# A change to a kernel

A Trainium2 kernel in raw Bass. Each change is traced through the code before it is run; then its result is given, and at the end why.

## The inputs

From the reference program:

~~~python
D_MODEL = 1024
BATCH = 1
SEQ = 128
DEPTH = 2
DEC_BATCH = 1
DEC_SEQ = 512
PAST_LEN = 128
GRID_W = 64
POOL_WINDOWS = (2, 4, 8, 16)
POOL_GROUPS = 4
POOL_GC = 128
POOL_WIDTH = POOL_GROUPS * POOL_GC
NA_HEADS = 8
NA_HEAD_DIM = 64
NA_WIDTH = NA_HEADS * NA_HEAD_DIM
NA_WIN_ROWS = 8
NA_WIN_COLS = 16
MLA_HEADS = 8
MLA_NOPE_DIM = 64
MLA_ROPE_DIM = 32
MLA_V_DIM = 64
MLA_QK_DIM = MLA_NOPE_DIM + MLA_ROPE_DIM
MLA_Q_LORA = 384
MLA_KV_LORA = 256
MLA_WIDTH = MLA_HEADS * MLA_V_DIM
N_BRANCHES = 3
BRANCH_WIDTH = 512
IN_SPLIT_SIZES = (POOL_WIDTH, NA_WIDTH, NA_WIDTH, NA_WIDTH, MLA_Q_LORA, MLA_KV_LORA, MLA_ROPE_DIM, N_BRANCHES * D_MODEL)
IN_COLS = POOL_WIDTH + 3 * NA_WIDTH + MLA_Q_LORA + MLA_KV_LORA + MLA_ROPE_DIM + N_BRANCHES * D_MODEL
N_GROUPS = 4
EXPERTS_PER_GROUP = 4
N_EXPERTS = N_GROUPS * EXPERTS_PER_GROUP
TOP_K = 2
EXPERT_FF = 256
ROPE_BASE = 10000.0
EPS = 1e-6
Q_BLOCK = 128
NEG_INF = -1e30
kernel_name = 'hybrid_diffusion_prefix_step'
~~~

The reference program's inputs, by name, type and shape:

~~~text
x_prompt: float32 [1, 128, 1024]
x_sample: float32 [1, 512, 1024]
cache_na_k: float32 [1, 2, 128, 8, 64]
cache_na_v: float32 [1, 2, 128, 8, 64]
cache_mla_ckv: float32 [1, 2, 128, 256]
cache_mla_kpe: float32 [1, 2, 128, 32]
c: float32 [1, 1024]
c_ctx: float32 [1024]
w_mod: float32 [2, 1024, 6144]
b_mod: float32 [2, 6144]
g_pre_mix: float32 [2, 1024]
g_post_mix: float32 [2, 1024]
g_pre_ffn: float32 [2, 1024]
g_post_ffn: float32 [2, 1024]
w_in: float32 [2, 1024, 5792]
w_pool: float32 [2, 4, 128, 128]
pool_scale: float32 [2, 512]
na_rpb: float32 [2, 8, 15, 31]
mla_q_norm: float32 [2, 384]
mla_w_uq: float32 [2, 384, 768]
mla_kv_norm: float32 [2, 256]
mla_w_ukv: float32 [2, 256, 1024]
w_branch: float32 [2, 3, 512, 1024]
w_out: float32 [2, 1024, 1024]
w_group_router: float32 [2, 1024, 4]
w_expert_router: float32 [2, 1024, 16]
w_exp_gate: float32 [2, 16, 1024, 256]
w_exp_up: float32 [2, 16, 1024, 256]
w_exp_down: float32 [2, 16, 256, 1024]
~~~

## The kernel

This version passes the check below. Parts that the changes do not touch are left out, as marked.

~~~python
import concourse.bass as bass
from concourse import mybir
from contextlib import ExitStack
F32 = mybir.dt.float32
F32R = mybir.dt.float32r
U32 = mybir.dt.uint32
ALU = mybir.AluOpType
ACT = mybir.ActivationFunctionType
AX_X = mybir.AxisListType.X
ds = bass.ds
P = 128
D = 1024
KD = D // P
N_CTX, N_LAT = 128, 512
T = N_CTX + N_LAT
TT = T // P
N_CACHE = 128
KEYS = T + N_CACHE
KT = KEYS // P
DEPTH = 2
# ... lines 21 to 23 left out
NH, HD = 8, 64
NM = NH * HD // P
RD = 32
QKD = HD + RD
QL, KVL = 384, 256
QT, KVT = QL // P, KVL // P
LOW = QL + KVL + RD
MOD = 6 * D
NMOD = MOD // 512
EPS = 1e-6
NG, EG = 4, 4
NE = NG * EG
FF = 256
FT = FF // P
DR = 14
POOL_W = (2, 4, 8, 16)
PADT = 8 + N_CTX + 16 + N_LAT + 8
C_AT, L_AT = 8, 8 + N_CTX + 16
BLOCK = P
NB = (2 * T + NE * (BLOCK - 1)) // BLOCK
NB += NB % 2
# ... lines 45 to 48 left out
NSLOT = 3
SLOT = 4096
# ... lines 51 to 54 left out
CONST_COLS = [("ident", P), ("tri", P), ("ones", P), ("mask", GW), ("rope", N_LAT), ("cos", 4 * RD), ("sin", 4 * RD),
              ("rev", TT * EG), ("tok", TT), ("blk", NB), ("first", NB + 1), ("behind", P),
              ("edge", 4 * 16)]
MODS = [(j, 0) for j in range(4, NMOD)] + [(j, 1) for j in range(4)]
N_NA, N_ML, N_IN = 2, 4, 6
# ... lines 60 to 63 left out
def mod_before(n):
    return n - 1 if n < N_IN else n - 2 if n >= N_IN + 2 else None
def plan_jobs():
    jobs = [("xt", t) for t in range(TT)]
# ... lines 68 to 97 left out
def plan_chunks():
# ... lines 99 to 102 left out
    chunks += mods(0, N_NA) + [(("ukv",), ("kn", NH - 1)), (("uq",), ("qm", NH - 1))] + mods(N_NA, N_IN)
# ... lines 104 to 106 left out
    chunks += [(("out", 0), ("y", TT - 1)), (("out", 1), ("y", TT - 1))] + mods(N_IN, NMOD)
    return chunks
def bass_hybrid_step(nc, x0, k_cache_t, v_cache, ckv_cache_t, kpe_cache_t, c_t, mod_aux, w_mod, w_in, w_pool,
                     pool_scale, rpb_rows, q_norm, kv_norm, w_uq, w_ukv, w_branch, w_out, w_router,
                     w_gate, w_up, w_down, consts, zeros,
                     x_res, o_nk_t, o_nv, o_ckv_t, o_kpe):
# ... lines 113 to 117 left out
    with ExitStack() as ctx:
        sems = []
        def sem(name):
            s = ctx.enter_context(nc.semaphore(name))
            sems.append(s)
            return s
        def sb(name, shape, dt=F32):
            return ctx.enter_context(nc.sbuf_tensor(name, shape, dt))
        def twins(name, n):
            with nc.sbuf_tensor(name + "_r", [P, n], F32R) as as_r:
                pass
            return sb(name, [P, n]), as_r
        ring = sb("ring", [P, NSLOT * SLOT])
        hT = sb("hT", [P, KD * T])
        ysT, ysT_r = twins("ysT", 2 * NM * T)
        NQ_W, T_W, NK_W, NV_W = NM * T, NH * DR * GW, NM * KEYS, KT * 512
        R1_W = NQ_W + T_W + NK_W + NV_W
        r1, r1_r = twins("r1", R1_W)
        PART = KD * 256
        mid, mid_r = twins("mid", 4 * PART)
        LOW_W = QT * T + KVT * KEYS
        assert LOW_W + KEYS + 2 * LOW + 4 * T <= 4 * PART
        u_sb = sb("u_sb", [P, NM * PADT])
# ... lines 141 to 146 left out
        def view(buf, at, n, **kw):
            v = buf[:, at:at + n]
            if kw:
                (name, size), = kw.items()
                v = v.rearrange(f"p ({name} z) -> p {name} z", **{name: size})
            return v
        low_t = view(mid, 0, LOW_W)
        kpeT = view(mid, LOW_W, KEYS)
        low_tm = view(mid, LOW_W + KEYS, 2 * LOW)
        pp = view(mid, LOW_W + KEYS + 2 * LOW, 4 * T)
        w_high = [view(mid_r, 2 * i * PART, PART, k=KD) for i in range(2)]
# ... lines 158 to 167 stand in the diff
        tb = view(r1, NQ_W, T_W, h=NH)
        nkT = view(r1, NQ_W + T_W, NK_W, m=NM)
        nv = view(r1, NQ_W + T_W + NK_W, NV_W, t=KT)
        qT = view(r1, 0, NH * T, h=NH)
        kT = view(r1, NH * T, NH * KEYS, h=NH)
        vm = view(r1, NH * T + NH * KEYS, KT * 512, t=KT)
        assert NH * T + NH * KEYS + KT * 512 <= R1_W
# ... lines 175 to 177 left out
        probs = [view(pp, 0, T), view(pp, T, T), view(low_tm, 0, T)]
        probT = [view(pp, 2 * T, T), view(pp, 3 * T, T)]
        c_probs, c_probT = view(pp, 0, NH * P, h=NH), view(pp, 2 * T, NH * P, h=NH)
        yT = [None, view(ysT, 0, NM * T, m=NM), view(ysT, NM * T, NM * T, m=NM)]
        u_pad = view(u_sb, 0, NM * PADT, m=NM)
        sum_a = view(ysT, NM * T, PADT)
        sum_b = view(ysT, NM * T + PADT, PADT)
        mergedT = view(hT, 0, KD * T, k=KD)
        yT[0] = view(r1, 2 * KD * T, NM * T, m=NM)
        sig = view(r1, (2 * KD + NM) * T, 2 * T, a=2)
        prod = view(r1, (2 * KD + NM + 2) * T, 2 * T, a=2)
        x2 = view(r1, KD * T, TT * D, t=TT)
        gb1 = view(u_sb, 0, 2 * D, a=2)
        bc2 = view(r1, 0, 4 * D, a=4)
        yb = view(pp, 0, 2 * D, a=2)
        h2 = view(ysT, 0, TT * D, t=TT)
        h2T = view(low_t, 0, 2 * D, a=2)
        squares = view(r1, 4 * D, D)
        tail = (2 * KD + NM + 4) * T
        st_ml = view(r1, NH * T + NH * KEYS + KT * 512, 512)
        assert NH * T + NH * KEYS + KT * 512 + 512 + 1024 <= R1_W and tail + 512 <= R1_W
        aux_na, aux_ml = view(ysT, NM * T + 2 * PADT, 1024), view(r1, R1_W - 1024, 1024)
        st_in = view(low_tm, T, 512)
        aux = [aux_na] * N_NA + [aux_ml] * (N_IN - N_NA) + [view(low_tm, 0, 1024), view(low_t, 2 * D, 1024)] * 3
# ... lines 202 to 216 stand in the diff
        where = {}
        for name, n in CONST_COLS:
            where[name] = (at, at + n)
# ... lines 220 to 227 left out
        sm_at = [0]
        def sm(n):
            a = sm_at[0]
# ... lines 231 to 237 stand in the diff
        c_max, c_sum, c_inv = sm(NH), sm(NH), sm(NH)
        negms = [negm] + [sm(1) for _ in range(2)]
        rsums = [rsum[:, i:i + 1] for i in range(3)]
        cvraw = sm(2 * KD)
        LG = NG + NE
        lg = sm(TT * LG).rearrange("p (t n) -> p t n", t=TT)
        def smt(n):
            return sm(TT * n).rearrange("p (t n) -> p t n", t=TT)
# ... lines 246 to 249 left out
        both = sm(2 * TT).rearrange("p (i n) -> p i n", n=1)
        slot1, slot2 = both[:, 0:TT, :], both[:, TT:2 * TT, :]
        place = sm(2 * TT).rearrange("p (i n) -> p i n", n=1)
        reached = view(pp, 512, 2 * TT * (NB + 1), i=2 * TT)
        in_block = view(pp, 1024, 2 * TT * NB, i=2 * TT)
        at_place = view(low_t, 0, 2 * TT * P, i=2 * TT)
        elm, big = smt(4), smt(1)
        rot = sm(RD)
        swapped = view(low_tm, T, N_LAT)
        n_e, blocks, blk_end, blk_start = sm(NE), sm(NE), sm(NE), sm(NE)
        bexp, npair_f, halves = sm(NB), sm(1), sm(NB // 2)
        bcmp = view(pp, 0, NB * NE, a=NB)
        slot_ids = ids[:, 0:2 * TT]
        blk_ids = ids[:, 16:16 + NB]
        pair_count = ids[:, 16 + NB:17 + NB]
        src_id = [ids[:, 60:61], ids[:, 61:62]]
        src_ids = sb("src_ids", [P, NB], U32)[:, :]
        pair = [ctx.enter_context(nc.psum_tensor(f"pair{i}", [P, 1024], F32)) for i in range(NPAIR)]
        opair = ctx.enter_context(nc.psum_tensor("opair", [P, 1024], F32))
        MID = 512 - T // 2
# ... lines 270 to 296 stand in the diff
        caches_out, kpe_out = sem("caches_out"), sem("kpe_out")
        q_ready = sem("q_ready")
        c_shifted, c_exped, c_scaled = sem("c_shifted"), sem("c_exped"), sem("c_scaled")
        biased, exped, scaled, pv_done, o_freed = (sem(n) for n in ("biased", "exped", "scaled", "pv_done", "o_freed"))
        merged, x2_in, gb_in, bc2_in = sem("merged"), sem("x2_in"), sem("gb_in"), sem("bc2_in")
        x2_new, h2_ready, h2_stored = sem("x2_new"), sem("h2_ready"), sem("h2_stored")
        routed_a, routed_b, chosen, slots_ready, marks_ready, blocks_ready = (
            sem(n) for n in ("routed_a", "routed_b", "chosen", "slots_ready", "marks_ready", "blocks_ready"))
        id_ready, ran_on = sem("id_ready"), sem("ran_on")
        xg_in = [sem(f"xg_in{i}") for i in range(2)]
        picked = [sem(f"picked{i}") for i in range(TT)]
        up_in = [sem(f"up_in{i}") for i in range(2)]
        down_in = [sem(f"down_in{i}") for i in range(2)]
        t_filled, t_freed, h_filled, sil_ready, hid_ready, y_filled, y_read = (
            sem(n) for n in ("t_filled", "t_freed", "h_filled", "sil_ready", "hid_ready", "y_filled", "y_read"))
# ... lines 312 to 318 stand in the diff
                eng.wait_ge(freed[PAIR_OF[key]], USE_OF[key] - 1)
            return pair[PAIR_OF[key]]
        def await_job(eng, key):
# ... lines 322 to 325 left out
        def half_source(eng, i):
            key, a, _ = HALVES[i]
            eng.wait_ge(landed[SLOT_OF[key]], 16 * FILL_OF[key])
            return view(ring, SLOT_OF[key] * SLOT, SLOT, k=KD)[:, :, a * 256:(a + 1) * 256]
        def await_mod_stored(eng, n):
            eng.wait_ge(mod_stored[n % 2], 16 * (n // 2 + 1))
        block = ctx.enter_context(nc.Block())
        @block.sync
        def _(sp):
            sp.dma_start(cst[:, :], consts).then_inc(consts_in, 16)
            sp.dma_start(cvraw, c_t).then_inc(cv_in, 16)
# ... lines 337 to 343 stand in the diff
                for g in range(2):
                    for i, c0 in enumerate((D, 0)):
                        sp.dma_start(bc1[g][:, i, :], mod_rows[g:g + 1, c0:c0 + D].partition_broadcast(P)).then_inc(signal, 16)
            sp.wait_ge(pro_stored, 16)
            load_rows(pro_bc_in)
            with sp.Fori(0, DEPTH) as L:
                def src(key):
                    kind = key[0]
                    wl = w_in[ds(L, 1)].rearrange("a (k p) n -> p (a k) n", p=P)
                    if kind == "mod":
                        j, ahead = MODS[key[1]]
                        w = w_mod[ds((L + ahead) % DEPTH, 1)].rearrange("a (k p) n -> p (a k) n", p=P)
# ... lines 356 to 362 left out
                    if kind == "ukv":
                        return w_ukv[ds(L, 1)].rearrange("a (k p) n -> p (a k) n", p=P)
                    if kind == "uq":
                        return w_uq[ds(L, 1)].rearrange("a (k p) n -> p (a k) n", p=P)
                    if kind == "gate":
                        c0 = G_AT + key[2] * D + key[1] * 512
                        return wl[:, :, c0:c0 + 512]
                    if kind == "branch":
                        w = w_branch[ds(L, 1)].rearrange("a n (k p) d -> p (a n k) d", p=P)
# ... lines 372 to 377 stand in the diff
                        n = stored[0]
                        j = MODS[n][0]
# ... lines 380 to 386 stand in the diff
                        if last_reader is None:
                            sp.wait_ge(parts_ready, HALF_OF[(before, 1)] + 1)
# ... lines 389 to 391 left out
                            store_mods(before[1])
                    s = src(key)
# ... lines 394 to 399 stand in the diff
                        if mod_before(n) is not None:
                            store_mods(mod_before(n))
# ... lines 402 to 405 left out
                        if n == N_IN:
                            store_mods(n - 1)
                            await_mod_stored(sp, n - 1)
                            await_job(sp, ("gate", KD - 1, 2))
                        sp.dma_start(aux[n][0:2], mod_aux[ds((L + ahead) % DEPTH, 1)][:, j:j + 1].rearrange("a b r n -> (a b r) n"))\
                            .then_inc(aux_in[n % 2], 16)
                sp.wait_ge(blocks_ready, 1)
                n_pairs = sp.value_load(pair_count[0:1], min_val=1, max_val=NB // 2)
                await_job(sp, ("mod", NMOD - 2))
                with sp.Fori(0, n_pairs) as it:
                    for s in range(2):
                        if s:
                            await_job(sp, ("mod", NMOD - 1))
                        e = sp.value_load(blk_ids[0:1, ds(it * 2 + s, 1)], min_val=0, max_val=NE - 1)
                        sp.wait_ge(h_filled, it * 2 + (s + 1))
                        for w, at_ in ((w_gate, 0), (w_up, 2048)):
                            sp.dma_start(w13[s][:, at_:at_ + 2048].rearrange("p (k f) -> p k f", k=KD),
                                         w[ds(L * NE + e, 1)].rearrange("a (k p) f -> p (a k) f", p=P)).then_inc(up_in[s], 16)
                        sp.wait_ge(y_filled, it * 2 + (s + 1))
                        sp.dma_start(w2s[s].rearrange("p (k f) -> p k f", k=FT),
                                     w_down[ds(L * NE + e, 1)].rearrange("a (k p) f -> p (a k) f", p=P)).then_inc(down_in[s], 16)
# ... lines 427 to 432 stand in the diff
                        sp.wait_ge(added, t + 1)
# ... lines 434 to 451 stand in the diff
                steps = [0]
                def chain(ins):
# ... lines 454 to 461 stand in the diff
                act.dma_start(view(wpool_sb, 0, NM * P, g=NM), layer(w_pool).rearrange("a g c d -> c (a g) d")).then_inc(small_in, 16)
                act.dma_start(view(router_sb, 0, KD * LG, k=KD), layer(w_router).rearrange("a (k p) n -> p (a k) n", p=P)).then_inc(small_in, 16)
                def split_high(i):
                    if i >= 2:
# ... lines 466 to 477 stand in the diff
                act.dma_start(nkT[:, :, T:KEYS], layer(k_cache_t).rearrange("a (m p) t -> p (a m) t", p=P)).then_inc(caches_in, 16)
                act.dma_start(nv[:, KT - 1, :], layer(v_cache).rearrange("a p n -> p (a n)")).then_inc(caches_in, 16)
                for t in range(TT):
                    ps = await_job(act, ("xt", t))
                    nc.scalar.copy(h_high[:, t, :], ps[:, :]).then_inc(h_high_ready, 1)
                    nc.scalar.copy(h_t[:, :, t * P:(t + 1) * P], ps[:, :].rearrange("p (k c) -> p k c", k=KD))\
                        .then_inc(freed[PAIR_OF[("xt", t)]], 1)
# ... lines 485 to 505 left out
                act.dma_start(kpeT[HD:QKD, T:KEYS], layer(kpe_cache_t).rearrange("a p t -> p (a t)")).then_inc(caches_in, 16)
                tr = layer(rpb_rows).rearrange("a q h r c -> q (a h) r c")
# ... lines 508 to 520 stand in the diff
                                         accum_out=ss2[:, 2 * t:2 * t + 1])
                    nc.scalar.activation(pp[:, QL:QL + KVL], ps[:, LMID + QL:LMID + QL + KVL], ACT.Square,
                                         accum_out=ss2[:, 2 * t + 1:2 * t + 2]).then_inc(low_sq, 1)
# ... lines 524 to 536 left out
                def attention(kind, base):
# ... lines 538 to 542 left out
                    for i in range(len(units) + LAG_PV):
# ... lines 544 to 551 left out
                        if i < len(units):
                            act.wait_ge(biased, base + i + 1)
                            if kind == "na":
                                nc.scalar.activation(probs[i % 3], probs[i % 3], ACT.Exp,
                                                     bias=negms[i % 3], accum_out=rsums[i % 3]).then_inc(exped, 1)
                            else:
# ... lines 558 to 560 left out
                                nc.scalar.activation(probs[i % 3], ps[:, MID:MID + T], ACT.Exp,
                                                     bias=negms[i % 3], scale=scale, accum_out=rsums[i % 3])\
# ... lines 563 to 580 left out
                await_mod_stored(act, 1)
                for g in range(2):
                    act.dma_start(gb1[:, g, :], mod_rows[g:g + 1, 2 * D:3 * D].partition_broadcast(P)).then_inc(gb_in, 16)
                for i, (m, n) in enumerate(MERGE):
                    ps = await_job(act, ("gate", m, n))
                    if i >= 2:
                        await_read(act, ("branch", *MERGE[i - 2]))
                    nc.scalar.activation(sig[:, i % 2, :], ps[:, MID:MID + T], ACT.Sigmoid)\
                        .then_inc(freed[PAIR_OF[("gate", m, n)]], 1)
# ... lines 590 to 595 stand in the diff
                for g in range(2):
                    act.dma_start(bc2[:, 2 * g, :], mod_rows[g:g + 1, 4 * D:5 * D].partition_broadcast(P)).then_inc(bc2_in, 16)
                    act.dma_start(bc2[:, 2 * g + 1, :], mod_rows[g:g + 1, 3 * D:4 * D].partition_broadcast(P)).then_inc(bc2_in, 16)
# ... lines 599 to 605 left out
                def root(t, count):
                    act.wait_ge(ms3, count)
                    nc.scalar.activation(rs[:, t:t + 1], rs[:, t:t + 1], ACT.Sqrt).then_inc(root3, 1)
                for t in range(TT):
                    ps = await_job(act, ("y", t))
                    if t >= 2:
                        act.wait_ge(x2_new, t - 1)
                    nc.scalar.activation(yb[:, t % 2, :], ps[:, :], ACT.Square, accum_out=ss[:, t:t + 1]).then_inc(sq3, 1)
                    root(t, 2 * t + 1)
                    act.wait_ge(x2_new, t + 1)
                    if t >= 1:
                        act.wait_ge(sq3, 2 * t)
                    nc.scalar.activation(squares, x2[:, t, :], ACT.Square,
                                         accum_out=ss[:, t:t + 1]).then_inc(sq3, 1)
                    root(t, 2 * t + 2)
# ... lines 621 to 637 stand in the diff
                    for s in range(2):
                        act.wait_ge(h_filled, it * 2 + (s + 3))
                        nc.scalar.activation(sil[:, s, :], pair[1][:, s * 512:s * 512 + FF], ACT.Silu).then_inc(sil_ready, 1)
                        act.wait_ge(y_filled, it * 2 + (s + 3))
                        act.wait_ge(yo_stored[s], it * 16 + 16)
# ... lines 643 to 650 stand in the diff
                first_gated(0)
                for t in range(TT):
# ... lines 653 to 662 stand in the diff
        @block.vector
        def _(dve):
            V = nc.vector
            dve.wait_ge(consts_in, 16)
            dve.wait_ge(pro_aux_in, 16)
            for i in range(4):
                dve.wait_ge(pro_filled, i + 1)
                V.scalar_tensor_tensor(out=pro_st[0:2, i, :], in0=pair[i // 2][0:2, (i % 2) * 512:(i % 2 + 1) * 512],
                                       scalar=float(i // 2), in1=pro_aux[0:2, i, 0:512],
# ... lines 672 to 677 stand in the diff
                def link(ins):
                    ins.then_inc(dve_step, 1)
                    steps[0] += 1
                    dve.wait_ge(dve_step, steps[0])
                def mod_rows_of(n):
                    ps = await_job(dve, ("mod", n))
                    dve.wait_ge(aux_in[n % 2], 16 * (n // 2 + 1))
                    if mod_before(n) is not None:
                        await_mod_stored(dve, mod_before(n))
                    one = 1.0 if MODS[n][0] // 2 in (1, 4) else 0.0
                    V.scalar_tensor_tensor(out=modst[n][0:2], in0=ps[0:2, 0:512], scalar=one, in1=aux[n][0:2, 0:512],
                                           op0=ALU.add, op1=ALU.add).then_inc(freed[PAIR_OF[("mod", n)]], 1)
                    await_read(dve, ("mod", n))
                    V.tensor_tensor(modst[n][0:2], modst[n][0:2], aux[n][0:2, 512:1024], ALU.mult).then_inc(mod_row, 1)
                def split_low(i):
# ... lines 693 to 710 stand in the diff
                    V.tensor_tensor(h_low[:, t, :].rearrange("p (k c) -> p k c", k=KD), h_t[:, :, t * P:(t + 1) * P],
                                    h_high[:, t, :].rearrange("p (k c) -> p k c", k=KD), ALU.subtract)\
                        .then_inc(h_parts_ready, 1)
# ... lines 714 to 739 left out
                for t in range(TT):
                    dve.wait_ge(low_sq, t + 1)
                    V.tensor_scalar(rs2[:, 2 * t:2 * t + 1], ss2[:, 2 * t:2 * t + 1], 1.0 / QL, EPS, ALU.mult, ALU.add)
                    V.tensor_scalar(rs2[:, 2 * t + 1:2 * t + 2], ss2[:, 2 * t + 1:2 * t + 2], 1.0 / KVL, EPS,
                                    ALU.mult, ALU.add).then_inc(low_ms, 1)
# ... lines 745 to 751 left out
                    if t:
# ... lines 753 to 759 left out
                        last = V.tensor_tensor(kp, kp, rot, ALU.add)
# ... lines 761 to 765 left out
                def attention(kind, base, n_mod):
                    n = 1 if kind == "na" else 2
                    def maxima(i):
                        h, t = units[i]
                        ps = await_job(dve, (kind + "s", i))
                        if kind == "na":
# ... lines 772 to 774 left out
                            V.tensor_tensor_reduce(probs[i % 3][:, 0:N_LAT], ps[:, MID:MID + N_LAT],
                                                   tb[:, h, r0 * GW:r0 * GW + N_LAT], 1.0, LEAST,
                                                   ALU.add, ALU.max, mxs[i % 2][:, 0:1])
                            V.tensor_scalar(probs[i % 3][:, N_LAT:T], ps[:, MID + N_LAT:MID + T], 1.0, LEAST,
                                            ALU.mult, ALU.max, accum_out=mxs[i % 2][:, 1:2])\
# ... lines 780 to 801 left out
                    dve.sem_inc(c_shifted, 1)
                    dve.wait_ge(c_exped, n)
                    link(V.tensor_reduce(c_sum, c_probs, AX_X, ALU.add))
# ... lines 805 to 829 left out
                for h in range(NH):
# ... lines 831 to 838 left out
                    V.tensor_tensor(qT[HD:QKD, h, N_CTX:T], qT[HD:QKD, h, N_CTX:T], swapped[HD:QKD], ALU.add)\
# ... lines 840 to 847 left out
                await_mod_stored(dve, N_IN - 1)
                split_low(N_WIN + 1)
                dve.wait_ge(g_parts_ready, KD)
                for i, (m, n) in enumerate(MERGE):
# ... lines 852 to 856 left out
                    if n:
                        await_read(dve, ("branch", m, n))
                        ins = V.tensor_tensor(mergedT[:, m, :], mergedT[:, m, :], prod[:, i % 2, :], ALU.add)
# ... lines 860 to 863 left out
                def inverse_root(t, count):
                    dve.wait_ge(sq3, count)
                    V.tensor_scalar(rs[:, t:t + 1], ss[:, t:t + 1], 1.0 / D, EPS, ALU.mult, ALU.add).then_inc(ms3, 1)
                    dve.wait_ge(root3, count)
                    link(V.reciprocal(rstd[:, t:t + 1], rs[:, t:t + 1]))
# ... lines 869 to 871 left out
                dve.wait_ge(gb_in, 32)
                dve.wait_ge(x2_in, 16)
                for t in range(TT):
                    g = min(t, 1)
                    inverse_root(t, 2 * t + 1)
                    V.scalar_tensor_tensor(out=yb[:, t % 2, :], in0=pair[PAIR_OF[("y", t)]][:, :], scalar=rstd[:, t:t + 1],
# ... lines 878 to 880 left out
                    V.tensor_tensor(x2[:, t, :], x2[:, t, :], yb[:, t % 2, :], ALU.add).then_inc(x2_new, 1)
# ... lines 882 to 884 left out
                    link(V.scalar_tensor_tensor(out=h2[:, t, :], in0=x2[:, t, :], scalar=rstd[:, t:t + 1],
                                                in1=bc2[:, 2 * g, :], op0=ALU.mult, op1=ALU.mult))
                    V.tensor_tensor(h2[:, t, :], h2[:, t, :], bc2[:, 2 * g + 1, :], ALU.add).then_inc(h2_ready, 1)
                    if t >= 2:
                        logits(t - 2)
                mod_rows_of(N_IN)
                logits(TT - 2)
                mod_rows_of(N_IN + 1)
# ... lines 893 to 910 left out
                link(V.tensor_reduce(el, ch1.rearrange("p t (g e) -> p t e g", g=NG), AX_X, ALU.add))
                link(V.reduce_max(m1, el, AX_X))
                first_max(el, oh1, m1)
                link(V.scalar_tensor_tensor(out=elm, in0=oh1, scalar=NEG, in1=el, op0=ALU.mult, op1=ALU.add))
# ... lines 915 to 921 left out
                V.tensor_tensor(chs, ch1, ch2, ALU.add).then_inc(chosen, 1)
                mod_rows_of(N_IN + 2)
                dve.wait_ge(routed_b, 2)
                V.tensor_reduce(gsum, e4, AX_X, ALU.add)
                link(V.tensor_scalar(m1, m2, 1.0, None, ALU.add))
# ... lines 927 to 934 left out
                for t in range(1, TT):
                    link(V.tensor_tensor(slots[:, t, :], pos[:, t, :], n_e, ALU.add))
                    link(V.tensor_tensor(n_e, tot[:, t, :], n_e, ALU.add))
                dve.sem_inc(freed[PAIR_OF[("cnt", 0)]], 1)
                link(V.tensor_scalar(blocks, n_e, 0.0, None, ALU.is_gt))
                for j in range(1, TT):
                    link(V.scalar_tensor_tensor(out=blocks, in0=n_e, scalar=float(j * BLOCK), in1=blocks,
                                                op0=ALU.is_gt, op1=ALU.add))
                link(V.tensor_tensor_scan(blk_end, ones[:, 0:NE], blocks, 0.0, ALU.mult, ALU.add))
                link(V.tensor_tensor(blk_start, blk_end, blocks, ALU.subtract))
                for t in range(TT):
                    last = V.scalar_tensor_tensor(out=slots[:, t, :], in0=blk_start, scalar=float(BLOCK),
                                                  in1=slots[:, t, :], op0=ALU.mult, op1=ALU.add)
# ... lines 948 to 950 left out
                V.tensor_reduce(slot1, ch1, AX_X, ALU.add)
                link(V.tensor_reduce(slot2, ch2, AX_X, ALU.add))
                n2 = [P, 2 * TT, NB + 1]
                link(V.tensor_tensor(reached, both.to_broadcast(n2), const("first").unsqueeze(1).to_broadcast(n2), ALU.is_ge))
                link(V.tensor_reduce(place, reached, AX_X, ALU.add))
                link(V.scalar_tensor_tensor(out=place, in0=place, scalar=-float(BLOCK), in1=both, op0=ALU.mult, op1=ALU.add))
                V.tensor_tensor(at_place, place.to_broadcast([P, 2 * TT, P]),
                                const("behind").unsqueeze(1).to_broadcast([P, 2 * TT, P]), ALU.is_equal)
                link(V.tensor_tensor(in_block, reached[:, :, 0:NB], reached[:, :, 1:NB + 1], ALU.subtract))
                for k in range(2):
                    half = in_block[:, k * TT:(k + 1) * TT, :]
                    ins = V.tensor_tensor(half, half, const("tok").unsqueeze(2).to_broadcast([P, TT, NB]), ALU.mult)
                ins.then_inc(marks_ready, 1)
                V.tensor_copy(slot_ids.unsqueeze(2), both).then_inc(slots_ready, 1)
                link(V.tensor_tensor(bcmp, blk_end.unsqueeze(1).to_broadcast([P, NB, NE]),
                                     const("blk").unsqueeze(2).to_broadcast([P, NB, NE]), ALU.is_le))
                link(V.tensor_reduce(bexp, bcmp, AX_X, ALU.add))
                link(V.tensor_scalar(bexp, bexp, float(NE - 1), None, ALU.min))
                V.tensor_copy(blk_ids, bexp)
                link(V.tensor_scalar(halves, const("blk")[:, 0:NB:2], blk_end[:, NE - 1:NE], None, ALU.is_lt))
                link(V.tensor_reduce(npair_f, halves, AX_X, ALU.add))
                V.tensor_copy(pair_count, npair_f).then_inc(blocks_ready, 1)
                mod_rows_of(N_IN + 3)
                mod_rows_of(N_IN + 4)
                ps = await_job(dve, ("list", 0))
                V.tensor_copy(src_ids, ps[:, 0:NB]).then_inc(freed[PAIR_OF[("list", 0)]], 1)
                dve.sem_inc(t_filled, 2)
                dve.sem_inc(h_filled, 2)
                dve.sem_inc(y_filled, 2)
                mod_rows_of(N_IN + 5)
                dve.sem_inc(t_freed, 1)
                dve.sem_inc(hid_ready, 3)
# ... lines 983 to 985 left out
                def hidden(b, s):
                    dve.wait_ge(sil_ready, b + 2)
                    V.tensor_tensor(hid[:, s, :], sil[:, s, :], pair[1][:, s * 512 + FF:s * 512 + 2 * FF], ALU.mult)\
                        .then_inc(hid_ready, 1)
                dve.wait_ge(blocks_ready, 1)
                n_pairs = dve.value_load(pair_count[0:1], min_val=2, max_val=NB // 2)
                transposed(0, 0)
                with dve.Fori(0, n_pairs - 1) as it:
# ... lines 994 to 1000 left out
                dve.wait_ge(gb_in, 64)
                def mix(t):
                    a, b = picks[t][:, 0, :], picks[t][:, 1, :]
                    dve.wait_ge(gated, t + 1)
                    dve.wait_ge(picked[t], 32)
                    V.scalar_tensor_tensor(out=a, in0=b, scalar=gate2[:, t, :], in1=a, op0=ALU.mult, op1=ALU.add)\
                        .then_inc(mixed, 1)
                mix(0)
                for t in range(TT):
                    a = picks[t][:, 0, :]
# ... lines 1011 to 1013 left out
                    V.scalar_tensor_tensor(out=a, in0=a, scalar=rstd[:, t:t + 1], in1=gb2[:, min(t, 1), :],
                                           op0=ALU.mult, op1=ALU.mult).then_inc(normed, 1)
                dve.wait_ge(normed, TT)
                V.tensor_tensor(x2[:, TT - 1, :], x2[:, TT - 1, :], a, ALU.add).then_inc(x2_new, 1)
                dve.wait_ge(x2_new, TT + 1)
                dve.sem_inc(layer_done, 1)
# ... lines 1020 to 1022 left out
        def _(pool):
            G = nc.gpsimd
            pool.wait_ge(consts_in, 16)
            with pool.Fori(0, DEPTH) as L:
                steps = [0]
                def link(ins):
                    ins.then_inc(pool_step, 1)
                    steps[0] += 1
                    pool.wait_ge(pool_step, steps[0])
                for t in range(TT - 2):
                    pool.wait_ge(h_high_ready, t + 1)
                    await_read(pool, ("xt", t))
                    G.tensor_tensor(h_low[:, t, :].rearrange("p (k c) -> p k c", k=KD), h_t[:, :, t * P:(t + 1) * P],
                                    h_high[:, t, :].rearrange("p (k c) -> p k c", k=KD), ALU.subtract)\
                        .then_inc(h_parts_ready, 1)
                pool.wait_ge(bias_in, 32)
                tbr = r1[:, NQ_W:NQ_W + T_W].rearrange("p (r c) -> p r c", c=GW)
                G.tensor_tensor(tbr, tbr, const("mask").unsqueeze(1).to_broadcast([P, NH * DR, GW]), ALU.add)\
# ... lines 1041 to 1043 left out
                for g, w in enumerate(POOL_W):
                    u = u_pad[:, g, :]
                    link(G.tensor_tensor(sum_a[:, 1:PADT], u[:, 0:PADT - 1], u[:, 1:PADT], ALU.add))
                    cur, nxt, lo, hi = sum_a, sum_b, 1, PADT
                    for d in (1, 2, 4)[:g]:
                        link(G.tensor_tensor(nxt[:, lo + d:hi - d], cur[:, lo:hi - 2 * d], cur[:, lo + 2 * d:hi], ALU.add))
# ... lines 1050 to 1069 left out
                n_pairs = pool.value_load(pair_count[0:1], min_val=1, max_val=NB // 2)
                with pool.Fori(0, n_pairs) as it:
                    for s in range(2):
                        pool.wait_ge(t_filled, it * 2 + (s + 1))
                        pool.sem_inc(ran_on, 1)
                        G.tensor_copy(src_id[s], src_ids[:, ds(it * 2 + s, 1)]).then_inc(id_ready, 1)
                        pool.wait_ge(id_ready, it * 2 + (s + 1))
                        pool.sem_inc(ran_on, 1)
# ... lines 1078 to 1081 left out
                pool.sem_inc(ran_on, 1)
                for t in range(TT):
                    for k in range(2):
                        i = k * TT + t
                        pool.indirect_dma_start(picks[t][:, k, :], None, expert_out,
                                                bass.IndirectOffsetOnAxis(ap=slot_ids[:, i:i + 1], axis=0))\
                            .then_inc(picked[t], 16)
                for t in range(TT):
                    pool.wait_ge(picked[t], 32)
                for t in range(TT - 1):
                    pool.wait_ge(normed, t + 1)
                    G.tensor_tensor(x2[:, t, :], x2[:, t, :], picks[t][:, 0, :], ALU.add).then_inc(added, 1)
                pool.wait_ge(added, TT - 1)
                pool.dma_reset()
                pool.sem_inc(layer_done, 1)
# ... lines 1097 to 1099 left out
        def _(pe):
            pe.wait_ge(cv_ready, 1)
            pe.wait_ge(consts_in, 16)
            for i in range(4):
                pe.wait_ge(pro_in[i], 16)
                for k in range(KD):
                    last = nc.tensor.matmul(pair[i // 2][0:2, (i % 2) * 512:(i % 2 + 1) * 512], cvec[:, k, :],
                                            pro_w[i][:, k, :], start=k == 0, stop=k == KD - 1)
                last.then_inc(pro_filled, 1)
            pe.wait_ge(pro_rows, 4)
            with pe.Fori(0, DEPTH) as L:
                def chunk(key, k, n):
                    pe.wait_ge(landed[SLOT_OF[key]], 16 * FILL_OF[key])
                    return view(ring, SLOT_OF[key] * SLOT, k * n, k=k)
# ... lines 1114 to 1156 left out
                for t in range(TT):
                    pe.wait_ge(h_ready, t + 1)
                    turned(("xt", t), [(hb[:, t % 2, k * P:(k + 1) * P], k * P) for k in range(KD)])
# ... lines 1160 to 1174 left out
                await_read(pe, ("xt", TT - 1))
# ... lines 1176 to 1253 left out
                w = chunk(("uq",), QT, 1024)
# ... lines 1255 to 1300 left out
                def list_tokens(_):
                    pe.wait_ge(marks_ready, 1)
                    ps = pair_for(pe, ("list", 0))
                    for i in range(2 * TT):
                        last = mm(ps[:, 0:NB], at_place[:, i, :], in_block[:, i, :], i == 0, i == 2 * TT - 1)
# ... lines 1306 to 1309 left out
                for n in range(NMOD - 3, NMOD):
# ... lines 1311 to 1314 left out
                n_pairs = pe.value_load(pair_count[0:1], min_val=2, max_val=NB // 2)
# ... lines 1316 to 1343 left out
                with pe.Fori(0, n_pairs - 1) as it:
# ... lines 1345 to 1357 left out
                pe.sem_inc(layer_done, 1)
                pe.wait_ge(go["pe"], 1)
                pe.sem_clear(go["pe"])
def kernel(**inputs):
# ... lines 1362 to 1368 left out
    ar["x0"] = np.concatenate([a["x_prompt"][0], a["x_sample"][0]])
    ar["k_cache_t"] = a["cache_na_k"][0].reshape(DEPTH, N_CACHE, NH * HD).transpose(0, 2, 1)
# ... lines 1371 to 1386 left out
    uq = a["mla_w_uq"].reshape(DEPTH, QL, NH, QKD)
# ... lines 1388 to 1439 left out
~~~

## The check

Each version is built for the chip and then run in the instruction-level simulator with its race detector on. The run must end, and the outputs must be finite and agree with the reference within bounds. A version can fail by a data race, a semaphore race, a deadlock, NaN or inf, wrong values, a read of memory that it has not written, or a refusal by the build. The simulator fills memory that was never written with NaN and refuses most reads of bytes that still belong to an earlier tile.

## Change 1, to the kernel above

~~~diff
--- before.py
+++ after.py
@@ -158,10 +158,10 @@
         w_low = [view(mid_r, (2 * i + 1) * PART, PART, k=KD) for i in range(2)]
         h_high, h_low = view(ysT_r, 0, TT * D, t=TT), view(r1_r, NQ_W, TT * D, t=TT)
         g_high, g_low = view(r1_r, 0, KD * T, k=KD), view(r1_r, KD * T, KD * T, k=KD)
-        xt = view(ysT, 0, TT * D, t=TT)
+        xt = view(r1, KD * T, TT * D, t=TT)
         bc1 = [view(hT, 2 * D, 2 * D, a=2),
                view(r1, 13 * D, 2 * D, a=2)]
-        assert 12 * D + 4 * FF <= 13 * D and 15 * D <= R1_W
+        assert 12 * D + 4 * FF <= 13 * D and 15 * D <= R1_W and KD * T == 5 * D
         hb = view(pp, 0, 2 * D, a=2)
         h_t = view(hT, 0, KD * T, k=KD)
         nqT = view(r1, 0, NQ_W, m=NM)
@@ -202,15 +202,15 @@
         modst = [st_in] * N_NA + [st_ml] * (N_IN - N_NA) + [view(r1, tail, 512), view(pp, 2 * D, 512)] * 3
         w13 = [view(ring, (1 - s) * 6144, 4096) for s in range(2)]
         w2s = [view(ring, (1 - s) * 6144 + 4096, 2048) for s in range(2)]
-        pro_w = [view(ring, i * SLOT, SLOT, k=KD) for i in range(3)] + [view(r1, 0, SLOT, k=KD)]
-        pro_aux = view(r1, SLOT, 4 * 1024, a=4)
-        pro_st = view(r1, 2 * SLOT, 4 * 512, a=4)
+        pro_w = [view(ring, i * SLOT, SLOT, k=KD) for i in range(3)] + [view(hT, 0, SLOT, k=KD)]
+        pro_aux = view(ysT, 0, 4 * 1024, a=4)
+        pro_st = view(mid, 0, 4 * 512, a=4)
         xg = view(r1, 0, 2 * D, a=2)
         xgT = view(r1, 2 * D, 2 * D, a=2)
         yo = view(r1, 10 * D, 2 * D, a=2)
         sil = view(r1, 12 * D, 2 * FF, a=2)
         hid = view(r1, 12 * D + 2 * FF, 2 * FF, a=2)
-        gb2 = view(u_sb, 0, 2 * D, a=2)
+        gb2 = view(hT, 0, 2 * D, a=2)
         picks = [view(ysT, 2 * t * D, 2 * D, a=2) if t < 2 else view(r1, (0, 2, 10)[t - 2] * D, 2 * D, a=2) for t in range(TT)]
         assert 10 * D >= 2 * KD * T and 12 * D + 4 * FF <= R1_W
         at = 0
@@ -231,7 +231,7 @@
             sm_at[0] += n
             assert sm_at[0] <= 1000
             return small[:, a:a + n]
-        ss, rs, rstd = sm(8), sm(8), sm(8)
+        ss, ssx, rs, rstd = sm(8), sm(8), sm(8), sm(8)
         ss2, rs2, rstd2 = sm(12), sm(12), sm(12)
         mx, negm, rsum, rinv = sm(2), sm(1), sm(3), sm(2)
         mxs = [mx, sm(2)]
@@ -270,27 +270,28 @@
         TMID = 512 - 2 * P
         KMID = 512 - KEYS // 2
         LMID = 512 - LOW // 2
+        spare = 2 * T // BLOCK
         mod_rows = nc.dram_tensor("mod_rows", [2, MOD], F32).ap()
         h2_rows = nc.dram_tensor("h2_rows", [T, D], F32).ap()
         expert_out = nc.dram_tensor("expert_out", [NB * BLOCK, D], F32).ap()
-        consts_in, x_copied, cv_in, cv_ready = (
-            ctx.enter_context(nc.semaphore(n)) for n in ("consts_in", "x_copied", "cv_in", "cv_ready"))
+        consts_in, x_loaded, x_stored, cv_in, cv_ready = (
+            ctx.enter_context(nc.semaphore(n)) for n in ("consts_in", "x_loaded", "x_stored", "cv_in", "cv_ready"))
         pro_in = [ctx.enter_context(nc.semaphore(f"pro_in{i}")) for i in range(4)]
-        pro_aux_in, pro_filled, pro_step, pro_rows, pro_stored, pro_bc_in = (
-            ctx.enter_context(nc.semaphore(n)) for n in ("pro_aux_in", "pro_filled", "pro_step", "pro_rows", "pro_stored", "pro_bc_in"))
+        pro_aux_in, pro_filled, pro_step, pro_rows, pro_stored, pro_bc_in, x_squared = (
+            ctx.enter_context(nc.semaphore(n)) for n in ("pro_aux_in", "pro_filled", "pro_step", "pro_rows", "pro_stored", "pro_bc_in", "x_squared"))
         layer_done = ctx.enter_context(nc.semaphore("layer_done"))
         go = {e: ctx.enter_context(nc.semaphore("go_" + e)) for e in ("pe", "act", "dve", "pool")}
         filled = [sem(f"filled{i}") for i in range(NPAIR)]
         freed = [sem(f"freed{i}") for i in range(NPAIR)]
         landed = [sem(f"landed{i}") for i in range(NSLOT)]
         aux_in = [sem(f"aux_in{i}") for i in range(2)]
-        mod_row, bc_in, x_in = sem("mod_row"), sem("bc_in"), [sem(f"x_in{i}") for i in range(TT)]
+        mod_row, bc_in = sem("mod_row"), sem("bc_in")
         mod_stored = [sem(f"mod_stored{i}") for i in range(2)]
         bias_in, bias_masked, caches_in, small_in, kpe_in = (sem(n) for n in ("bias_in", "bias_masked", "caches_in", "small_in", "kpe_in"))
         pooled, pool_step, kpe_copied = (sem(n) for n in ("pooled", "pool_step", "kpe_copied"))
         dve_step, act_step = sem("dve_step"), sem("act_step")
         ms_ready, root_ready = sem("ms_ready"), sem("root_ready")
-        sq_ready, h_ready = sem("sq_ready"), sem("h_ready")
+        h_ready = sem("h_ready")
         high_ready, parts_ready, h_high_ready, h_parts_ready, g_high_ready, g_parts_ready = (
             sem(n) for n in ("high_ready", "parts_ready", "h_high_ready", "h_parts_ready", "g_high_ready", "g_parts_ready"))
         low_sq, low_ms, low_root, low_scaled = sem("low_sq"), sem("low_ms"), sem("low_root"), sem("low_scaled")
@@ -312,7 +313,7 @@
         yo_stored = [sem(f"yo_stored{i}") for i in range(2)]
         rows_zeroed = sem("rows_zeroed")
         gated, normed, added = sem("gated"), sem("normed"), sem("added")
-        mixed, x_stored, sq3, ms3, root3 = (sem(n) for n in ("mixed", "x_stored", "sq3", "ms3", "root3"))
+        mixed, sq3, ms3, root3 = (sem(n) for n in ("mixed", "sq3", "ms3", "root3"))
         assert [s.num for s in sems] == list(range(sems[0].num, sems[-1].num + 1))
         def pair_for(eng, key):
             if USE_OF[key] > 1:
@@ -337,7 +338,8 @@
             for i in range(4):
                 sp.dma_start(pro_w[i], w_mod[0, :, i * 512:(i + 1) * 512].rearrange("(k p) n -> p k n", p=P)).then_inc(pro_in[i], 16)
             sp.dma_start(pro_aux[0:2], mod_aux[0, 0:4].rearrange("b r n -> r b n")).then_inc(pro_aux_in, 16)
-            sp.dma_start(x_res, x0).then_inc(x_copied, 16)
+            sp.dma_start(xt, x0.rearrange("(t p) d -> p t d", p=P)).then_inc(x_loaded, 16)
+            sp.dma_start(x_res, x0).then_inc(x_stored, 16)
             sp.wait_ge(pro_rows, 4)
             sp.dma_start(mod_rows[:, 0:4 * 512].rearrange("r (b n) -> r b n", b=4), pro_st[0:2]).then_inc(pro_stored, 16)
             def load_rows(signal):
@@ -372,6 +374,13 @@
                         return w[:, 4 * key[2]:4 * key[2] + 4, key[1] * 512:(key[1] + 1) * 512]
                     w = w_out[ds(L, 1)].rearrange("a (k p) n -> p (a k) n", p=P)
                     return w[:, :, key[1] * 512:(key[1] + 1) * 512]
+                def zero_spare_blocks():
+                    spare_blocks = expert_out.rearrange("(b p) d -> b p d", p=P)
+                    n_zeroed = (NB - spare) - L * (NB - spare - 1)
+                    with sp.Fori(0, n_zeroed) as b:
+                        sp.dma_start(spare_blocks[ds(b + spare, 1)].rearrange("a p d -> p (a d)"), zeros).then_inc(rows_zeroed, 16)
+                    with sp.Fori(0, L * (NB - spare - 1) + 1):
+                        sp.sem_inc(rows_zeroed, 16)
                 stored = [0]
                 def store_mods(upto):
                     while stored[0] <= upto:
@@ -380,7 +389,6 @@
                         sp.wait_ge(mod_row, n + 1)
                         sp.dma_start(mod_rows[:, j * 512:(j + 1) * 512], modst[n][0:2]).then_inc(mod_stored[n % 2], 16)
                         stored[0] += 1
-                sp.wait_ge(x_in[TT - 1], 16)
                 for i, (key, _) in enumerate(chunks):
                     if i >= NSLOT:
                         before, last_reader = chunks[i - NSLOT]
@@ -394,6 +402,8 @@
                     k, n = s.shape[1], s.shape[2]
                     dst = view(ring, SLOT_OF[key] * SLOT, k * n, k=k)
                     sp.dma_start(dst, s).then_inc(landed[SLOT_OF[key]], 16)
+                    if key[0] == "uq":
+                        zero_spare_blocks()
                     if key[0] == "mod":
                         n = key[1]
                         j, ahead = MODS[n]
@@ -427,6 +437,7 @@
                 store_mods(NMOD - 1)
                 for n in (NMOD - 2, NMOD - 1):
                     await_mod_stored(sp, n)
+                sp.wait_ge(picked[TT - 1], 32)
                 load_rows(bc_in)
                 for t in range(TT):
                     if t < TT - 1:
@@ -434,18 +445,24 @@
                     else:
                         sp.wait_ge(x2_new, TT + 1)
                     sp.dma_start(x_res[t * P:(t + 1) * P, :], x2[:, t, :]).then_inc(x_stored, 16)
-                sp.wait_ge(x_stored, 16 * TT)
                 sp.wait_ge(bc_in, 64)
                 sp.wait_ge(layer_done, 4)
                 sp.sem_clear(range(sems[0].num, sems[-1].num + 1))
                 sp.sem_clear(layer_done)
                 for e in ("pe", "act", "dve", "pool"):
                     sp.sem_inc(go[e], 1)
+            sp.wait_ge(x_stored, 16 + DEPTH * 16 * TT)
         @block.scalar
         def _(act):
+            def token_squares(t):
+                nc.scalar.activation(mid[:, (3 + t) * D:(4 + t) * D], xt[:, t, :], ACT.Square, accum_out=ssx[:, t:t + 1])\
+                    .then_inc(x_squared, 1)
             act.wait_ge(cv_in, 16)
             nc.scalar.activation(cols[:, 0:2 * KD], cvraw, ACT.Silu).then_inc(cv_ready, 1)
-            act.wait_ge(x_copied, 16)
+            act.wait_ge(x_loaded, 16)
+            for t in range(TT):
+                token_squares(t)
+            act.wait_ge(x_squared, TT)
             with act.Fori(0, DEPTH) as L:
                 def layer(t):
                     return t[ds(L, 1)]
@@ -454,8 +471,6 @@
                     ins.then_inc(act_step, 1)
                     steps[0] += 1
                     act.wait_ge(act_step, steps[0])
-                for t in range(TT):
-                    act.dma_start(xt[:, t, :], x_res[t * P:(t + 1) * P, :]).then_inc(x_in[t], 16)
                 act.dma_start(cols[:, 2 * KD:2 * KD + NM], layer(pool_scale).rearrange("a p n -> p (a n)")).then_inc(small_in, 16)
                 act.dma_start(lown[:, 0:QT], layer(q_norm).rearrange("a p n -> p (a n)")).then_inc(small_in, 16)
                 act.dma_start(lown[:, QT:QT + KVT], layer(kv_norm).rearrange("a p n -> p (a n)")).then_inc(small_in, 16)
@@ -466,12 +481,6 @@
                         await_job(act, HALVES[i - 2][2])
                     w = half_source(act, i)
                     nc.scalar.copy(w_high[i % 2], w).then_inc(high_ready, 1)
-                for t in range(TT):
-                    act.wait_ge(x_in[t], 16)
-                    if t >= 2:
-                        act.wait_ge(sq_ready, t - 1)
-                    nc.scalar.activation(pp[:, t % 2 * D:(t % 2 + 1) * D], xt[:, t, :],
-                                         ACT.Square, accum_out=ss[:, t:t + 1]).then_inc(sq_ready, 1)
                 act.wait_ge(ms_ready, 1)
                 nc.scalar.activation(rs[:, 0:TT], rs[:, 0:TT], ACT.Sqrt).then_inc(root_ready, 1)
                 act.wait_ge(pro_stored, 16)
@@ -508,13 +517,6 @@
                 tb4 = tb.rearrange("p h (r c) -> p h r c", c=GW)
                 act.dma_start(tb4[0:GW], tr[:, :, 1:1 + DR, :]).then_inc(bias_in, 16)
                 act.dma_start(tb4[GW:P], tr[:, :, 0:DR, :]).then_inc(bias_in, 16)
-                out_blocks = expert_out.rearrange("(b p) d -> b p d", p=P)
-                spare = 2 * T // BLOCK
-                n_zeroed = (NB - spare) - L * (NB - spare - 1)
-                with act.Fori(0, n_zeroed) as b:
-                    act.dma_start(out_blocks[ds(b + spare, 1)].rearrange("a p d -> p (a d)"), zeros).then_inc(rows_zeroed, 16)
-                with act.Fori(0, L * (NB - spare - 1) + 1):
-                    act.sem_inc(rows_zeroed, 16)
                 for t in range(TT):
                     ps = await_job(act, ("low", t))
                     nc.scalar.activation(pp[:, 0:QL], ps[:, LMID:LMID + QL], ACT.Square,
@@ -590,6 +592,7 @@
                     if i % 2 and N_WIN + 2 + i // 2 < len(HALVES):
                         split_high(N_WIN + 2 + i // 2)
                 await_job(act, ("gate", KD - 1, 2))
+                act.wait_ge(x_stored, L * (16 * TT) + 16)
                 act.dma_start(x2, x_res.rearrange("(t p) d -> p t d", p=P)).then_inc(x2_in, 16)
                 for n in (N_IN - 2, N_IN - 1):
                     await_mod_stored(act, n)
@@ -621,17 +624,20 @@
                     if t:
                         tail_transposed(t - 1)
                 tail_transposed(TT - 1)
+                await_mod_stored(act, N_IN)
+                await_mod_stored(act, N_IN + 1)
+                for g in range(2):
+                    act.dma_start(gb2[:, g, :], mod_rows[g:g + 1, 5 * D:6 * D].partition_broadcast(P)).then_inc(gb_in, 16)
                 act.wait_ge(routed_a, 1)
                 nc.scalar.activation(e4, e4, ACT.Exp).then_inc(routed_b, 1)
                 act.wait_ge(routed_a, 2)
                 nc.scalar.activation(m2, m2, ACT.Exp).then_inc(routed_b, 1)
-                await_mod_stored(act, N_IN)
-                await_mod_stored(act, N_IN + 1)
                 act.wait_ge(rows_zeroed, 16 * (NB - spare + 1))
                 act.sem_inc(sil_ready, 1)
                 act.sem_inc(y_read, 3)
                 for s in range(2):
                     act.sem_inc(yo_stored[s], 16)
+                out_blocks = expert_out.rearrange("(b p) d -> b p d", p=P)
                 act.wait_ge(blocks_ready, 1)
                 n_pairs = act.value_load(pair_count[0:1], min_val=1, max_val=NB // 2)
                 with act.Fori(0, n_pairs) as it:
@@ -643,8 +649,6 @@
                         nc.scalar.copy(yo[:, s, :], (pair[2], opair)[s][:, :]).then_inc(y_read, 1)
                         act.wait_ge(y_read, it * 2 + (s + 4))
                         act.dma_start(out_blocks[ds(it * 2 + s, 1)].rearrange("a p d -> p (a d)"), yo[:, s, :]).then_inc(yo_stored[s], 16)
-                for g in range(2):
-                    act.dma_start(gb2[:, g, :], mod_rows[g:g + 1, 5 * D:6 * D].partition_broadcast(P)).then_inc(gb_in, 16)
                 def first_gated(t):
                     act.wait_ge(picked[t], 32)
                     nc.scalar.mul(picks[t][:, 0, :], picks[t][:, 0, :], gate1[:, t, :]).then_inc(gated, 1)
@@ -653,10 +657,17 @@
                     if t + 1 < TT:
                         first_gated(t + 1)
                     act.wait_ge(mixed, t + 1)
-                    nc.scalar.activation(hT[:, (t % 2) * D:(t % 2 + 1) * D], picks[t][:, 0, :], ACT.Square,
+                    nc.scalar.activation((hT, ysT)[t % 2][:, 4 * D:5 * D], picks[t][:, 0, :], ACT.Square,
                                          accum_out=ss[:, t:t + 1]).then_inc(sq3, 1)
                     root(t, 2 * TT + t + 1)
+                    if t:
+                        act.wait_ge(added, t)
+                        token_squares(t - 1)
+                act.wait_ge(x2_new, TT + 1)
+                await_mod_stored(act, NMOD - 1)
+                token_squares(TT - 1)
                 act.wait_ge(root3, 3 * TT)
+                act.wait_ge(x_squared, L * TT + 2 * TT)
                 act.sem_inc(layer_done, 1)
                 act.wait_ge(go["act"], 1)
                 act.sem_clear(go["act"])
@@ -672,6 +683,7 @@
                                        op0=ALU.add, op1=ALU.add).then_inc(pro_step, 1)
                 dve.wait_ge(pro_step, i + 1)
                 V.tensor_tensor(pro_st[0:2, i, :], pro_st[0:2, i, :], pro_aux[0:2, i, 512:1024], ALU.mult).then_inc(pro_rows, 1)
+            dve.wait_ge(x_squared, TT)
             dve.wait_ge(pro_bc_in, 64)
             with dve.Fori(0, DEPTH) as L:
                 steps = [0]
@@ -693,18 +705,17 @@
                     dve.wait_ge(high_ready, i + 1)
                     w = half_source(dve, i)
                     V.tensor_tensor(w_low[i % 2], w, w_high[i % 2], ALU.subtract).then_inc(parts_ready, 1)
-                dve.wait_ge(sq_ready, TT)
-                V.tensor_scalar(rs[:, 0:TT], ss[:, 0:TT], 1.0 / D, EPS, ALU.mult, ALU.add).then_inc(ms_ready, 1)
+                V.tensor_scalar(rs[:, 0:TT], ssx[:, 0:TT], 1.0 / D, EPS, ALU.mult, ALU.add).then_inc(ms_ready, 1)
                 dve.wait_ge(root_ready, 1)
                 link(V.reciprocal(rstd[:, 0:TT], rs[:, 0:TT]))
                 for t in range(TT):
-                    dve.wait_ge(x_in[t], 16)
                     rows = bc1[min(t, 1)]
                     if t >= 2:
                         await_job(dve, ("xt", t - 2))
                     link(V.scalar_tensor_tensor(out=hb[:, t % 2, :], in0=xt[:, t, :], scalar=rstd[:, t:t + 1],
                                                 in1=rows[:, 0, :], op0=ALU.mult, op1=ALU.mult))
                     V.tensor_tensor(hb[:, t % 2, :], hb[:, t % 2, :], rows[:, 1, :], ALU.add).then_inc(h_ready, 1)
+                dve.wait_ge(x_stored, L * (16 * TT) + 16)
                 for t in range(TT - 2, TT):
                     dve.wait_ge(h_high_ready, t + 1)
                     await_read(dve, ("xt", t))
~~~

### Trace

1. The diff, in order.
 - Views: `xt` moves from `ysT` to `r1[KD*T : KD*T+TT*D]`, plus an assert.
 - Prologue and tail: `pro_w[3]` to `hT`, `pro_aux` to `ysT`, `pro_st` to `mid`, `gb2` from `u_sb` to `hT`.
 - Small columns: `ssx` added, 8 columns.
 - Semaphores: `x_loaded`, `x_squared` added; `x_stored` leaves the cleared list; `x_copied`, `x_in`, `sq_ready` removed.
 - SP: loads `xt` from `x0`, issues `zero_spare_blocks`, drops the `x_in` wait, adds `picked[TT-1]`, drops the per-layer `x_stored` wait for one after the loop.
 - ACT: `token_squares` before the loop and in the tail; the reload of `xt` and the spare-block DMAs go; an `x_stored` wait before the `x2` load; `gb2` loaded earlier; squares scratch changed.
 - DVE: waits on `x_squared` before the loop, reads `ssx`, waits on `x_stored` before its two `h_low` tiles.

2. Addresses in `r1`, in fp32 columns. T=640, TT=5, KD*T=5120=5*D, so the new assert holds. `xt` is 5120..10240, the same bytes as `x2`. NQ_W=4*640=2560, so `h_low[t]` is 2560+1024t..3584+1024t. `nkT` starts at 2560+8*14*64=9728 if GW is GRID_W; its early cache DMA writes only columns T:KEYS, so from 9728+640=10368, beyond 10240. `bc1[1]` is 13312..15360 and `nv[:, KT-1, :]` starts at 15360. These early loads spare `xt`.

3. Prologue. `pro_st` is mid 0..2048; the squares scratch is mid 3072..8192, disjoint and within 4*PART=8192. `pro_aux` fills ysT 0..4096. `pro_w[3]` fills hT 0..4096, and `bc1[0]` at hT 2048..4096 is loaded after `sp.wait_ge(pro_stored, 16)`, which follows all four prologue matmul groups through `pro_rows`. Could `w_high[0]`, mid 0..2048, overwrite `pro_st` in flight? The printed start of the ACT body defines `split_high` and reaches `act.wait_ge(pro_stored, 16)` before any call. `hb` lies in mid at 5568..7616, under the scratch, and DVE's `wait_ge(x_squared, TT)` precedes it. Closed.

4. `ssx` in layer 0: five `token_squares` write it, and DVE waits for 5 first. In layer 1 the count is 10: ACT waits for `L * TT + 2 * TT` = 10 at L=0 before `layer_done`, and DVE re-enters only after the layer handshake. Adding 8 columns stays under an assert at 1000 whose total cannot be formed here.

5. Spare blocks. NB=(1280+2032)//128=25, made even to 26; spare=10. L=0: 16 DMAs and one 16-increment give 272. L=1: one DMA and 16 increments give 272. ACT waits for 16*(26-10+1)=272. The layer 1 zero write to `expert_out` follows layer 0's gathers, since Pool waits on `picked` before `layer_done`. Closed.

6. `gb2` at hT 0..2048 is loaded after the ACT loop over all `y` jobs, whose last read of `mergedT` is then over. MODS puts j=10,11 at n=6,7, and `await_mod_stored` for N_IN and N_IN+1 covers both. Can this earlier wait deadlock? DVE does `mod_rows_of(6)` and `(7)` before it needs `routed_b`, and SP stores row 7 on the step of mod 9, whose slot is that of mod 6. No need for ACT's exponentials is visible. Squares scratch hT/ysT 4096..5120 misses `gb2`, `bc1[0]` and `picks[0..1]`.

7. Tail `token_squares(t-1)` reads `x2[t-1]` after `act.wait_ge(added, t)`. The last waits for `x2_new` 6, and its scratch 7168..8192 overlaps `modst` of odd n at 7616..8128, ordered by `await_mod_stored(act, NMOD - 1)`. Closed.

8. `x_stored` counts. It is never cleared: 16 from x0, then 80 per layer. DVE and ACT wait for 16 at L=0 and 96 at L=1, each the full total possible then; the end waits for 176. Reading `x_res` into `x2` in layer 1 is ordered by ACT's 96. The layer 0 stores to `x_res` follow the x0 copy through DVE's 16. DRAM is in order.

9. SBUF side of those stores. SP issues `sp.dma_start(x_res[t * P:(t + 1) * P, :], x2[:, t, :]).then_inc(x_stored, 16)` and now goes on to `bc_in`, `layer_done` and the `go` increments without waiting for it. So in layer 1 five DMA reads of r1 5120..10240 may be outstanding. Who first overwrites those bytes? DVE's `h_low[3]` (5632..6656) and `h_low[4]` (6656..7680) follow its wait for 96.

10. Pool also writes `h_low`, for `t in range(TT - 2)`: t=0 is 2560..3584, t=1 is 3584..4608, t=2 is 4608..5632. The last overlaps `x2[:, 0, :]` (5120..6144) in 512 columns. Pool's waits are `h_high_ready` 3 and `await_read` of ("xt", 2). Does either carry `x_stored`? `h_high_ready` 3 comes from ACT after PE's job 2, which needs `h_ready` 3, which DVE gives inside the `hb` loop. DVE's `dve.wait_ge(x_stored, ...)` stands after that loop, and ACT's stands at the `x2` load much later. Neither is before Pool's third write.

11. Could another DMA order it? `bc_in` belongs to loads issued before the stores. The Trainium skill's DMA page says that within one queue of one engine a later completion shows an earlier descriptor has finished reading. That would need a wait on a later SP DMA, such as `landed`, before Pool's write. The printed ACT body goes from `pro_stored` through the two cache DMAs, issued by ACT, to the `h_high` copies with no `half_source` call, and DVE's printed path to `hb` has none. Some PE lines before the `xt` jobs are left out, so they cannot be quoted either way. The old version waited on `x_stored` at each layer end, so this hazard is new.

12. Weighing. Arithmetic, counts, liveness and the prologue aliases close. What remains is Pool's write of `h_low[2]` in layer 1 against the layer 0 store DMA reading `x2[:, 0, :]`, with no semaphore between them. Timing would usually let that early store finish, so values may be right, but an ordering-based detector should report it. The forecast is a data race in SBUF; a pass would need the detector to credit queue order or timing.

Verdict before the run: it fails with a data race (chance of passing: 30 in 100).

### Result

The version failed with a data race.

~~~text
RaceCondition: Single-core race (core 0)
WRITE(r1_r) without proper synchronization with prior op READ(r1) that updates x_stored to 32, but this WRITE only waited on x_stored >= 16. The prior op is SDMA packets on HWDGE queue of SP (qSPDynamicHW) engines 0,1,2,3,4,5,6,7,8,9,10,11,12,13,14,15 (#146 on engine 0).
Prior Instruction I-489 :  SP DMACopy wait:S[added]>=1 out=[dt.float32@out_x_res_set:[[1024, 128], [1, 1024]]] in=[dt.float32@r1_set+5120:[[15872, 128], [1, 1024]]] queue=qSPDynamicHW mode=Copy oob_is_err=True cce_op=AluOpType.bypass single_packet=False ant_dge_precooked=True  update:S[x_stored]+=16
Current Instruction I-2841 :  PL TensorTensor wait:S[freed2]>=1 out=[dt.float32r@r1_r_set+4608:[[15872, 128], [1, 1024]]] in=[dt.float32@hT_set+256:[[5120, 128], [640, 8], [1, 128]], dt.float32r@ysT_r_set+2048:[[5120, 128], [1, 1024]]] op=AluOpType.subtract  update:S[h_parts_ready]++1
~~~

## Trying a fix

Step 10 found this: I-2841 is Pool's `h_low[2]` (r1_r from 4608), I-489 the store of `x2[:, 0, :]` (r1 from 5120) that takes `x_stored` to 32. Pool holds only 16. It needs the count that DVE already awaits.

~~~diff
--- before.py
+++ after.py
@@ -1041,4 +1041,5 @@
                     steps[0] += 1
                     pool.wait_ge(pool_step, steps[0])
+                pool.wait_ge(x_stored, L * (16 * TT) + 16)
                 for t in range(TT - 2):
                     pool.wait_ge(h_high_ready, t + 1)
~~~

At L=1 Pool waits for 96, the full total of the copy and five stores, before any `h_low` write. Later stores wait on `added` or `x2_new`, which follow Pool's wait, so the count is exact and no cycle forms. At L=0 the 16 comes from the copy alone. The remaining risk is a layer 1 fault that this first race hid, perhaps in left-out lines; a pass is likelier. Chance of passing: 84 in 100.

The patched version passed the check.

The run confirms that Pool's missing wait was the fault and that no second one lay behind it; the patched version was not run on a chip. The patch cures the race with somewhat more order than needed: tiles 0 and 1 end at column 4608, below `x2`, so their overlap with the outstanding stores is given up. A wait just before tile 2 would do. The change's other parts stay.

## Why change 1 failed

The deciding rule is the Trainium skill's DMA page: the ordering an author has is the completion semaphore, reached in full. Before the change, SP's `sp.wait_ge(x_stored, 16 * TT)` ahead of the layer handshake supplied it for every engine. A chip has the fault too: a late read would store wrong rows in `x_res`. The handshake and the first three `xt` jobs lie between the store and Pool's write, but none of them waits for the store; this was not run on a chip.

The trace in hindsight. The forecast was right, with the right cause. Step 10 decided it, and step 9 supplied the removed wait and the stores left in flight. Step 11 could not exclude an ordering through left-out PE lines; the message settles that for the checker, which found none. The trace named no second fault, and the patched version's pass fits the counts it closed in steps 5 and 8.

To carry over. When an end-of-iteration wait for DMA stores is removed and replaced by later waits, list every engine's next compute writes that overlap the stored bytes, and check that each one is ordered after the full completion count of the store, or of a later DMA of the same queue on the same DMA engines, not only those on the engines given the new wait.
